# A change to a kernel

A Trainium2 kernel in Tile. Each change is traced through the code before it is run; then its result is given, and at the end why.

## The inputs

From the reference program:

~~~python
D_MODEL = 1024
BATCH = 1
SEQ = 512
DEPTH = 1
GRID_W = 64
CTX_LEN = 256
EPS = 1e-6
MIX_WIDTH = D_MODEL
MLA_HEADS = 8
MLA_NOPE = 64
MLA_ROPE = 32
MLA_V = 64
MLA_Q_RANK = 256
MLA_KV_RANK = 128
MLA_WIDTH = MLA_HEADS * MLA_V
LRU_WIDTH = MIX_WIDTH - MLA_WIDTH
LRU_BLOCKS = 8
LRU_BLOCK = LRU_WIDTH // LRU_BLOCKS
CONV_W = 4
CONV_LEFT = 2
RG_C = 8.0
ROPE_BASE = 10000.0
ROPE_AXIS = MLA_ROPE // 2
ATTN_SCALE = (MLA_NOPE + MLA_ROPE) ** -0.5
Q_BLOCK = 128
COL_Q = 0
COL_KV = COL_Q + MLA_Q_RANK
COL_KR = COL_KV + MLA_KV_RANK
COL_LRU_X = COL_KR + MLA_ROPE
COL_LRU_G = COL_LRU_X + LRU_WIDTH
IN_COLS = COL_LRU_G + LRU_WIDTH
N_EXPERTS = 64
TOP_K = 8
N_GROUPS = 8
TOPK_GROUPS = 4
EXPERT_FF = 256
SHARED_FF = 256
ROUTED_SCALE = 2.5
DISPATCH_BLOCK = 256
kernel_name = "hymba_mla_rglru_moe_dit_layer"
~~~

The reference program's inputs, by name, type and shape:

~~~text
x: float32 [1, 512, 1024]
c: float32 [1, 1024]
ctx: float32 [1, 256, 1024]
c_ctx: float32 [1024]
w_mod: float32 [1, 1024, 6144]
b_mod: float32 [1, 6144]
norm_mix_g: float32 [1, 1024]
w_in: float32 [1, 1024, 1440]
q_norm_g: float32 [1, 256]
w_q_up: float32 [1, 256, 768]
kv_norm_g: float32 [1, 128]
w_kv_up: float32 [1, 128, 1024]
conv_w: float32 [1, 4, 512]
conv_b: float32 [1, 512]
lru_w_a: float32 [1, 2, 8, 64, 64]
lru_b_a: float32 [1, 2, 512]
lru_w_x: float32 [1, 2, 8, 64, 64]
lru_b_x: float32 [1, 2, 512]
lru_lambda: float32 [1, 2, 512]
w_out: float32 [1, 1024, 1024]
norm_ffn_g: float32 [1, 1024]
router_w: float32 [1, 1024, 64]
router_bias: float32 [1, 64]
exp_w_gate: float32 [1, 64, 1024, 256]
exp_w_up: float32 [1, 64, 1024, 256]
exp_w_down: float32 [1, 64, 256, 1024]
sh_w_gate: float32 [1, 1024, 256]
sh_w_up: float32 [1, 1024, 256]
sh_w_down: float32 [1, 256, 1024]
final_norm_g: float32 [1024]
~~~

## The kernel

This version passes the check below. Parts that the changes do not touch are left out, as marked.

~~~python
from contextlib import ExitStack
import concourse.bass as bass
import concourse.tile as tile
from concourse import mybir
from concourse.bass import ds
from concourse.masks import make_identity
F32 = mybir.dt.float32
F32R = mybir.dt.float32r
BF = mybir.dt.bfloat16
I32 = mybir.dt.int32
AF = mybir.ActivationFunctionType
OP = mybir.AluOpType
AX = mybir.AxisListType
PSUM = bass.MemoryType.PSUM
DRAM = bass.MemoryType.DRAM
P = 128
D = 1024
KT = D // P
S = 512
SC = 256
ST = S + SC
NT = S // P
NTA = ST // P
H = 8
NOPE = 64
ROPE = 32
DQK = NOPE + ROPE
QR = 256
KVR = 128
C_KV = QR
C_KR = QR + KVR
C_LX = C_KR + ROPE
LW = 512
C_LG = C_LX + LW
LT = LW // P
E = 64
TOPK = 8
FF = 256
EPS = 1e-6
SCALE = DQK ** -0.5
ROUTED_SCALE = 2.5
CONV_W = 4
GC = (2.0 / 3.141592653589793) ** 0.5
XP = 2 + S + 1 + 2 + SC + 1
UL = XP - 3
UC0 = S + 3
NF = 3
CAPS = ([(128, 128), (128, 64, 32), (128, 64), (128, 32), (128, 29), (128, 20), (128, 13), (128,), (128,), (123,),
         (118,), (113,), (108,), (105,), (64, 32), (64, 32), (64, 31), (64, 29), (64, 27), (64, 26), (64, 24), (64, 23),
         (64, 21), (64, 20), (64, 18), (64, 16), (64, 14), (64, 12), (64, 10), (64, 9)]
        + [(n,) for n in (64, 64, 64, 64, 64, 63, 62, 60, 59, 58, 56, 55, 54, 52, 51, 49, 48, 47, 46, 44, 43, 41, 39,
                          32, 32, 32, 32, 32, 30, 27, 24)] + [(128,)] * NF)
CAPS = [sum(32 if n <= 32 else 64 if n <= 64 else 128 for n in c) for c in CAPS]
NOV = 96
PRI = {
    "fout": 630, "frs": 500, "fsq": 290, "gates_ew": -152, "gates_pe": 133, "lgp": -2, "mod1": 1926,
    "norm1": -105, "norm2": 270, "prep_k": 1088, "prep_q": 812, "qproj": -26, "rope": -235,
    "scan": -1327, "sgu": -27, "small_params": -378, "smul": -125, "split_q": -98, "stage_at": 165,
    "stage_down": 809, "stage_gather": 80, "stage_sel": -470, "stage_trans": 58, "upd": 60, "vproj": 590
}
ENG = {
    "aT": "A", "asq": "D", "fx0": "D", "fx1": "D", "fx2": "P", "fx3": "P", "g0.h": "A", "g0.l": "P",
    "g1.h": "A", "g1.l": "D", "g2.h": "D", "g2.l": "P", "g3.h": "P", "g3.l": "P", "gw.h": "P",
    "gw.l": "P", "h2": "D", "h2T": "A", "hm": "P", "ht0": "D", "ht1": "A", "kr0.h": "P", "kr0.l": "P",
    "kr1.h": "D", "kr1.l": "P", "krh": "A", "krl": "D", "kvn.h": "A", "kvn.l": "D", "l0.h": "A",
    "l0.l": "D", "l1.h": "D", "l1.l": "P", "l2.h": "D", "l2.l": "P", "l3.h": "P", "l3.l": "P",
    "lg1": "P", "lg2": "D", "pk": "A", "pt0": "A", "pt1": "A", "qf": "A", "qn.h": "D", "qn.l": "P",
    "qr": "P", "qr0": "D", "rs": "D", "sT": "A", "sb": "D", "sgT": "A", "sq.h": "A", "sq.l": "D",
    "tb": "D", "u.h": "D", "u.l": "D", "vs": "A", "wk.h": "A", "wk.l": "D", "wkv.h": "P", "wkv.l": "P",
# ... lines 70 to 80 stand in the diff
FAR = 4096
def rope_tables():
    import numpy as np
    n = np.arange(S)
    pos = np.stack([n // 64, n % 64], axis=0).astype(np.float32)
    inv = (np.float32(10000.0) ** (-np.arange(0, 16, 2, dtype=np.float32) / np.float32(16))).astype(np.float32)
    t = np.zeros((64, S), np.float32)
    for a in range(2):
        for half in range(2):
            for j in range(8):
                ang = pos[a] * inv[j]
                r = a * 16 + half * 8 + j
                t[r] = np.cos(ang)
                t[32 + r] = np.sin(ang) * (1.0 if half else -1.0)
    return t
def tile_kernel(tc, x, c, ctx, c_ctx, w_mod, b_mod, norm_mix_g, w_in, q_norm_g, w_q_up, kv_norm_g, w_kv_up,
                conv_w, conv_b, lru_w_a, lru_b_a, lru_w_x, lru_b_x, lru_lambda, w_out, norm_ffn_g,
                router_w, router_bias, exp_w_gate, exp_w_up, exp_w_down, sh_w_gate, sh_w_up, sh_w_down,
                final_norm_g, rope_t, out, caps=None, dbg=None):
    nc = tc.nc
    caps = CAPS if caps is None else caps
    dbg = dbg or {}
    root = ExitStack()
    root.enter_context(tc.manual_schedule(engines={mybir.EngineType.SP}))
    PE, ACT, DVE, POOL, SP = nc.tensor, nc.scalar, nc.vector, nc.gpsimd, nc.sync
    cst = root.enter_context(tc.tile_pool(name="cst", bufs=1))
    dram = root.enter_context(tc.tile_pool(name="dram", bufs=1, space=DRAM))
    h2d = dram.tile([S, D], F32, name="h2d")
    acc = dram.tile([S + P, D], F32, name="acc")
    yd = dram.tile([S * TOPK, D], F32, name="yd")
    def pick(name, default):
        return {"A": ACT, "D": DVE, "P": POOL}[ENG.get(name, default)]
    def cp(name, default, dst, src):
        e = pick(name, default)
        (e.copy if e is ACT else e.tensor_copy)(dst, src)
    def after(ins, other, reason):
        tc.add_manual_dep(ins, other.name, mybir.DependencyInfo(mybir.DependencyClass.Sync, mybir.DependencyReason.DATA),
                          reason=reason)
    def prio(name):
        def deco(f):
            def g(*args, **kw):
                off = PRI.get(name, 0)
                if not off:
                    return f(*args, **kw)
                with tc.high_priority(offset=off):
                    return f(*args, **kw)
            return g
        return deco
    def dump(name, sb, view=None):
        if name in dbg:
            SP.dma_start(dbg[name] if view is None else view(dbg[name]), sb)
    ident = cst.tile([P, P], F32, name="ident")
    make_identity(nc, ident)
    ones = cst.tile([P, P], F32, name="ones")
    DVE.memset(ones, 1.0)
    def rsqrt(pool, dst, src, n, name):
        t = pool.tile([P, n], I32, name=name + "i", bufs=1)
        DVE.tensor_scalar(t, src.bitcast(I32), 1, None, op0=OP.logical_shift_right)
        t2 = pool.tile([P, n], I32, name=name + "j", bufs=1)
        DVE.tensor_scalar(t2, t, -1.0, float(0x5F3759DF), op0=OP.mult, op1=OP.add)
        y = t2.bitcast(F32)
        a = pool.tile([P, n], F32, name=name + "a", bufs=1)
        b = pool.tile([P, n], F32, name=name + "b", bufs=1)
        for it in range(3):
            DVE.tensor_tensor(a, y, y, op=OP.mult)
            DVE.scalar_tensor_tensor(b, a, -0.5, src, op0=OP.mult, op1=OP.mult)
            o = dst
            DVE.scalar_tensor_tensor(o, b, 1.5, y, op0=OP.add, op1=OP.mult)
            y = o
    st_K, st_B, st_A, st_H, st_L, st_P = (ExitStack() for _ in range(6))
    cs2 = st_K.enter_context(tc.tile_pool(name="cs2", bufs=1))
    tab = cs2.tile([P, S], F32, name="tab")
    prow = tab[:, 0:P]
    pcol = cs2.tile([P, 64], F32, name="pcol")
    POOL.memset(prow[0:64], 0.0)
    r0 = 0
    col = {}
    for nm, src, n in (("gmix", norm_mix_g[0].rearrange("(k p) -> k p", p=P), 8),
                       ("qg", q_norm_g[0].rearrange("(k p) -> k p", p=P), 2),
                       ("kvg", kv_norm_g[0].rearrange("(k p) -> k p", p=P), 1),
# ... lines 161 to 184 left out
    DVE.tensor_scalar(cth, cth, 0.5, 0.5, op0=OP.mult, op1=OP.add)
# ... lines 186 to 191 left out
    ps = st_P.enter_context(tc.tile_pool(name="psm", bufs=1, space=PSUM))
    pK = st_K.enter_context(tc.tile_pool(name="pK", bufs=1))
# ... lines 194 to 198 left out
    pB = st_B.enter_context(tc.tile_pool(name="pB", bufs=1))
    pA = st_A.enter_context(tc.tile_pool(name="pA", bufs=1))
    hH = pA.tile([P, KT, ST], F32R, name="hH")
    hL = pA.tile([P, KT, ST], F32R, name="hL")
    pH = st_H.enter_context(tc.tile_pool(name="pH", bufs=1))
# ... lines 204 to 211 left out
    def split(hi, lo, src, name):
        cp(name + ".h", "A", hi, src)
        pick(name + ".l", "D").tensor_tensor(lo, src, hi.bitcast(F32), op=OP.subtract)
# ... lines 215 to 305 left out
    def mm3(p, wt, k, first, last, lat=True, cx=True):
        hv, lv = wt
        for i, (w, m) in enumerate(((hv, hH), (hv, hL), (lv, hH))):
            st, sp = first and i == 0, last and i == 2
# ... lines 310 to 366 left out
    pZ = st_Z.enter_context(tc.tile_pool(name="pZ", bufs=1, side="right"))
    pL = st_L.enter_context(tc.tile_pool(name="pL", bufs=1, side="right"))
# ... lines 369 to 418 left out
    def small_params():
# ... lines 420 to 423 left out
        DVE.tensor_scalar(sm[0], sm[1], 2.0, None, op0=OP.add)
        DVE.reciprocal(sm[2], sm[0])
        DVE.tensor_tensor(sm[0], sm[1], sm[2], op=OP.mult)
        DVE.tensor_tensor(sm[1], sm[0], sm[0], op=OP.mult)
# ... lines 428 to 430 left out
        DVE.scalar_tensor_tensor(sm[2], sm[2], 1.0, sm[0], op0=OP.add, op1=OP.mult)
        DVE.tensor_scalar(sm[3], lam, -1.0, 0.0, op0=OP.mult, op1=OP.max)
        DVE.scalar_tensor_tensor(sm[3], sm[2], 2.0, sm[3], op0=OP.mult, op1=OP.add)
        DVE.tensor_scalar(spp, sm[3], 4.0, None, op0=OP.mult)
# ... lines 435 to 446 left out
    A, B, W = {}, {}, {}
# ... lines 448 to 472 left out
    def gates_ew(i, d, zs):
# ... lines 474 to 483 left out
        DVE.scalar_tensor_tensor(tx, tx, 1.0, us[i], op0=OP.add, op1=OP.mult)
        DVE.scalar_tensor_tensor(w, w, 1.0, ta, op0=OP.add, op1=OP.mult)
        A[i, d], W[i, d], B[i, d] = a, w, tx
# ... lines 487 to 490 left out
    def scan(i, d):
        a, b = A[i, d], B[i, d]
# ... lines 493 to 534 left out
    wg = wtile(C4, 0, "g0")
# ... lines 536 to 559 left out
        DVE.scalar_tensor_tensor(x_, h_, 1.0, x_, op0=OP.add, op1=OP.mult)
# ... lines 561 to 628 left out
    pT = st_T.enter_context(tc.tile_pool(name="pT", bufs=1))
# ... lines 630 to 638 left out
    def vproj(t):
# ... lines 640 to 642 left out
        cp("vs", "A", vsb[:, t].rearrange("p h d -> p (h d)"), p[:, 0:512])
    @prio("prep_kr")
    def prep_kr(i):
        for hh in range(2):
            cp("krh", "A", kHt[i][64:96, hh, :], krF[64:96, :])
            pick("krl", "D").tensor_tensor(kLt[i][64:96, hh, :], krF[64:96, :], kHt[i][64:96, hh, :].bitcast(F32), op=OP.subtract)
    @prio("prep_k")
    def prep_k(i, cx, p):
# ... lines 651 to 654 left out
        for hh in range(2):
            pv_ = p[64 * hh:64 * hh + 64, 0:c1 - c0]
            cp("pk", "A", kh[0:64, hh, c0:c1], pv_)
            DVE.tensor_tensor(kl[0:64, hh, c0:c1], pv_, kh[0:64, hh, c0:c1].bitcast(F32), op=OP.subtract)
    @prio("prep_q")
    def prep_q(i, hh, p, qf, rt, eng):
# ... lines 661 to 664 left out
        cp("qf", "A", qf, p)
        eng.tensor_tensor(rt[64:96, :], qf[64:96, :], tab[64:96, :], op=OP.mult)
        eng.tensor_tensor(qf[64:96, :], qf[96:128, :], tab[96:128, :], op=OP.mult)
        eng.tensor_tensor(qf[64:96, :], qf[64:96, :], rt[64:96, :], op=OP.add)
# ... lines 669 to 702 left out
    ps = st_P.enter_context(tc.tile_pool(name="psa", bufs=1, space=PSUM))
    pT2 = st_T2.enter_context(tc.tile_pool(name="pT2", bufs=1))
# ... lines 705 to 725 left out
        pm = pT2.tile([P, ST], F32, tag="P", name="P", bufs=2)
# ... lines 727 to 729 left out
    def scale(u):
        DVE.reciprocal(SM[u][:, 1:2], SM[u][:, 1:2])
        DVE.tensor_scalar(Pm[u], Pm[u], SM[u][:, 1:2], None, op0=OP.mult)
    @prio("trans")
    def trans(u):
        pt = pT2.tile([P, NTA, P], F32, tag="PT", name="PT", bufs=3)
        for hf in range(2):
# ... lines 737 to 741 left out
            cp(f"pt{hf}", "A", o, p[:, 0:3 * P])
# ... lines 743 to 761 left out
    for n, u in enumerate(units):
# ... lines 763 to 773 left out
        elif n == LT:
# ... lines 775 to 778 left out
            pW0 = root.enter_context(tc.tile_pool(name="pW0", bufs=1, side="right"))
            yH = pW0.tile([P, KT, S], F32R, tag="g0", name="yH")
# ... lines 781 to 801 left out
    pW1 = root.enter_context(tc.tile_pool(name="pW1", bufs=1, side="right"))
# ... lines 803 to 816 left out
    ps = st_X.enter_context(tc.tile_pool(name="pso", bufs=1, space=PSUM))
# ... lines 818 to 823 left out
    pW2 = root.enter_context(tc.tile_pool(name="pW2", bufs=1, side="right"))
    pR = root.enter_context(tc.tile_pool(name="pR", bufs=1))
    pE = root.enter_context(tc.tile_pool(name="pE", bufs=1))
    pO = st_O.enter_context(tc.tile_pool(name="pO", bufs=1))
# ... lines 828 to 830 left out
        return pE.tile([P, n], F32, tag=tag, name=name, bufs=b)
# ... lines 832 to 857 left out
    g2b = pR.tile([P, D], F32, name="g2b")
    brd(g2b, 6)
    jj = pR.tile([P, 8, 8], F32, name="jj")
    POOL.iota(jj, pattern=[[-1, 8], [1, 8]], base=0, channel_multiplier=0, allow_small_or_imprecise_dtypes=True)
    POOL.tensor_scalar(jj, jj, 0.0, None, op0=OP.is_lt)
    jj32 = pR.tile([P, NT, 8, 8], F32, name="jj32")
    POOL.tensor_copy(jj32, jj[:, None].to_broadcast([P, NT, 8, 8]))
    onb = pR.tile([P, P], BF, name="onb")
    POOL.memset(onb, 1.0)
    ltri = pR.tile([P, P], BF, name="ltri")
    POOL.memset(ltri, 1.0)
    POOL.affine_select(out=ltri, in_=ltri, pattern=[[1, P]], compare_op=OP.is_gt, fill=0.0, base=0, channel_multiplier=-1)
    ir = pR.tile([P, P], F32, name="ir")
    POOL.iota(ir, pattern=[[1, P]], base=0, channel_multiplier=0, allow_small_or_imprecise_dtypes=True)
    ic = pR.tile([P, 1], F32, name="ic")
    POOL.iota(ic, pattern=[[0, 1]], base=0, channel_multiplier=1, allow_small_or_imprecise_dtypes=True)
    isf = pR.tile([P, E], F32, name="isf")
    POOL.tensor_scalar(isf, ir[:, 0:E], float(NF), None, op0=OP.is_ge)
    spad = pR.tile([P, 1], F32, name="spad")
    POOL.tensor_scalar(spad, ic, float(S), None, op0=OP.add)
    icf = pR.tile([P, 1], F32, name="icf")
    POOL.tensor_scalar(icf, ic, float(NF), None, op0=OP.is_ge)
    posR = pR.tile([P, NT, E], F32, name="posR")
    V = pR.tile([P, NT, E, 7], BF, name="V")
# ... lines 882 to 909 left out
    DVE.scalar_tensor_tensor(A2, A2, 1.0, gfb, op0=OP.add, op1=OP.mult)
# ... lines 911 to 930 left out
    def tr2(t):
# ... lines 932 to 934 left out
        cp("h2T", "A", h2T[:, :, t * P:(t + 1) * P], p.rearrange("p (k t) -> p k t", k=KT))
# ... lines 936 to 959 left out
    order = ORDER
    GS, DS, NW = (5, 0, 1, 4, 2, 3), (0, 1, 2, 3, 4, 5), 6
# ... lines 962 to 978 left out
    blocks, at = [], 0
    for n, r in enumerate(order):
        if n >= E - LATE:
            assert caps[r] <= P
            at = 0
        for u in range(0, caps[r], 32):
            if at % P == 0:
                b = Blk()
                b.q, b.units, b.dyn, b.late = len(blocks), [], None, False
                blocks.append(b)
            blocks[-1].units.append((n, r, u))
            at += 32
    for b in blocks:
        ns = [u[0] for u in b.units]
        w = 128 if len(set(ns)) == 1 else 64 if len(ns) == 4 and ns[0] == ns[1] and ns[2] == ns[3] else 32
        b.tiles = [(c, min(w, 32 * len(ns) - c)) + b.units[c // 32] for c in range(0, 32 * len(ns), w)]
# ... lines 995 to 1001 left out
    for b in blocks[-LATE:]:
        b.late = True
    loads, seen, last = [], set(), {}
    for b in blocks:
# ... lines 1006 to 1008 left out
        for u in b.units:
            last[u[0]] = b.q
    loads = loads[:2 * NW] + sorted(loads[2 * NW:], key=lambda z: (z[2], z[1] == "d"))
    XS = NX - NW
# ... lines 1013 to 1025 left out
    def load_upto(m):
        while loads:
            n, what, _ = loads[0]
            r = order[n]
            if n > m or r < E - NF and "routed" not in state or n >= NW and last[prev[n]] > state[what]:
                return
            loads.pop(0)
            if n not in eid:
                eid[n] = r - (E - NF) if r >= E - NF else SP.value_load(eids[0:1, r:r + 1], min_val=0, max_val=E - 1)
# ... lines 1035 to 1051 left out
    st_M = ExitStack()
    st_M.enter_context(tc.manual_schedule(engines={mybir.EngineType.PE}))
# ... lines 1054 to 1062 left out
    DVE.tensor_scalar(scr, scr, 0.5, 0.5, op0=OP.mult, op1=OP.add)
# ... lines 1064 to 1071 left out
    DVE.tensor_reduce(m1, selg, axis=AX.X, op=OP.max)
    DVE.tensor_tensor(eq, selg, m1[:, :, None].to_broadcast(G), op=OP.is_equal)
    DVE.scalar_tensor_tensor(se, eq, -1e30, selg, op0=OP.mult, op1=OP.add)
    DVE.tensor_reduce(m2, se, axis=AX.X, op=OP.max)
    DVE.tensor_reduce(cn, eq, axis=AX.X, op=OP.add)
    DVE.tensor_scalar(cn, cn, 1.5, -1e30, op0=OP.is_lt, op1=OP.mult)
    DVE.tensor_tensor(cn, cn, m1, op=OP.add)
    DVE.tensor_tensor(m2, m2, cn, op=OP.max)
    DVE.tensor_tensor(m1, m1, m2, op=OP.add)
# ... lines 1081 to 1086 left out
    DVE.tensor_tensor(gt, gi, go, op=OP.is_gt)
    DVE.tensor_tensor(ge, gi, go, op=OP.is_equal)
    DVE.tensor_tensor(ge, ge, jj32, op=OP.mult)
    DVE.tensor_tensor(gt, gt, ge, op=OP.add)
    DVE.tensor_reduce(cn, eq, axis=AX.X, op=OP.add)
# ... lines 1092 to 1096 left out
        DVE.max(out=m8[:, t, :], in_=sel[:, t, :])
        DVE.match_replace(out=rep[:, t, :], in_to_replace=m8[:, t, :], in_values=sel[:, t, :], imm_value=-3e38)
    ch = pO.tile(T4, BF, name="ch")
    DVE.tensor_tensor(ch, sel, rep, op=OP.not_equal)
# ... lines 1101 to 1107 left out
    key = pO.tile([P, E], F32, name="key")
    kc = pR.tile([P, 4], F32, name="kc")
    DVE.tensor_scalar(key[0:E], pcn[0:E, 0:E], 64.0, 64.0, op0=OP.mult, op1=OP.add)
    DVE.tensor_copy(kc[0:E, 1:2], pcn[0:E, E:E + 1])
    DVE.tensor_tensor(key[0:E], key[0:E], isf[0:E], op=OP.mult)
    DVE.tensor_scalar(kc[0:E, 0:1], kc[0:E, 1:2], 64.0, 64.0, op0=OP.mult, op1=OP.add)
    DVE.tensor_tensor(key[0:E], key[0:E], ir[0:E, 0:E], op=OP.subtract)
    DVE.scalar_tensor_tensor(kc[0:E, 0:1], kc[0:E, 0:1], icf[0:E], ic[0:E], op0=OP.mult, op1=OP.subtract)
    DVE.tensor_scalar(key[0:E], key[0:E], kc[0:E, 0:1], None, op0=OP.is_gt)
    DVE.tensor_reduce(kc[0:E, 2:3], key[0:E], axis=AX.X, op=OP.add)
    perm = pR.tile([P, E], F32, name="perm")
# ... lines 1119 to 1121 left out
    eids = pR.tile([1, E], I32, name="eids")
    DVE.tensor_copy(eids, pe_[0:1, 0:E])
    dump("eids", eids)
    state["routed"] = True
    load_upto(NF)
    ws = se.rearrange("p (t g) j -> p t (g j)", t=NT)
    wsum = pO.tile([P, NT], F32, name="wsum")
    DVE.tensor_tensor(ws, ch, scr, op=OP.mult)
    DVE.tensor_reduce(wsum, ws, axis=AX.X, op=OP.add)
    DVE.reciprocal(wsum, wsum)
    DVE.tensor_scalar(wsum, wsum, ROUTED_SCALE, None, op0=OP.mult)
    DVE.tensor_tensor(ws, ws, wsum[:, :, None].to_broadcast(T4), op=OP.mult)
    ppos = pn("ppos")
    for t in range(NT):
        for t2 in range(t + 1):
            PE.matmul(ppos[:, t * E:(t + 1) * E], ltri if t2 == t else onb, ch[:, t2, :], start=(t2 == 0), stop=(t2 == t))
    pm1 = eq.rearrange("p (t g) j -> p t (g j)", t=NT)
    DVE.scalar_tensor_tensor(pm1.rearrange("p t e -> p (t e)"), ppos[:, 0:NT * E], 1.0,
                             ch.rearrange("p t e -> p (t e)"), op0=OP.add, op1=OP.mult)
    sgu(2, 4, 6)
    sTs = []
    for src in (pm1, ws):
        p = pn("ptr")
        for t in range(NT):
            PE.transpose(p[0:E, t * P:(t + 1) * P], src[:, t, :], ident)
        sTs.append(et("sv", "sT"))
        cp("sT", "A", sTs[-1][0:E, :], p[0:E, :])
    sgu(2, 6, 8)
    def ranked(sT):
        p = pn("ppr")
        for t in range(NT):
            PE.matmul(p[:, t * E:(t + 1) * E], sT[0:E, t * P:(t + 1) * P], perm[0:E], start=True, stop=True)
        return p[:, 0:NT * E].rearrange("p (t e) -> p t e", t=NT)
    def tables(pw_):
        DVE.tensor_scalar(rep, posR, 0.5, None, op0=OP.is_ge)
        cnt = et("sv", "cnt")[:, 0:NT * E]
        for t in range(NT):
            DVE.tensor_tensor_scan(cnt[:, t * E:(t + 1) * E], ones[:, 0:E], rep[:, t, :], 0.0, op0=OP.mult, op1=OP.add)
        DVE.tensor_scalar(V[:, :, :, 3], cnt.rearrange("p (t e) -> p t e", t=NT), -1.0, None, op0=OP.add)
        DVE.tensor_copy(V[:, :, :, 4], pw_)
        DVE.tensor_tensor(rep, pw_, V[:, :, :, 4], op=OP.subtract)
        DVE.tensor_copy(V[:, :, :, 5], rep)
        DVE.tensor_tensor(rep, rep, V[:, :, :, 5], op=OP.subtract)
        DVE.tensor_copy(V[:, :, :, 6], rep)
    pse = None
    @prio("stage_sel")
    def stage_sel(b):
        b.sv = sv = pE.tile([P, NT, P], BF, tag="svb", name="sv", bufs=2)
        if b.rows < P:
            DVE.memset(sv, 0.0)
        for c, w, n, r, u in b.runs:
            col_ = posR[:, :, r] if b.dyn is None else b.dyn[0]
            DVE.tensor_tensor(sv[:, :, c:c + w], iot[:, u:u + w][:, None, :].to_broadcast([P, NT, w]),
                              col_[:, :, None].to_broadcast([P, NT, w]), op=OP.is_equal)
    yw = []
    @prio("stage_gather")
    def stage_gather(b, p=None, c0=0, c1=7):
        if p is None:
            p = pse.tile([P, 512], F32, tag="ix", name="ix", bufs=1)
        for c, w, n, r, u in b.tiles:
            for t in range(NT):
                v = V[:, t, r, c0:c1] if b.dyn is None else b.dyn[1][:, t, :]
                PE.matmul(p[c:c + w, c0:c1], b.sv[:, t, c:c + w], v, start=(t == 0), stop=(t == NT - 1))
        m = b.rows
        if c0 == 0:
            b.tk = tk = pE.tile([P, 1], F32, tag="t1", name="t1", bufs=4)
            b.ix = pE.tile([P, 1], I32, tag="bix", name="bix", bufs=8)
            DVE.tensor_reduce(tk[0:m], p[0:m, 0:3], axis=AX.X, op=OP.add)
            DVE.tensor_scalar(b.ix[0:m], tk[0:m], float(FAR), None, op0=OP.add)
            b.hg = et("hg", "hg")
            POOL.indirect_dma_start(out=b.hg[0:m], out_offset=None, in_=h2d,
                                    in_offset=bass.IndirectOffsetOnAxis(ap=b.ix[0:m, :1], axis=0),
                                    bounds_check=S - 1, oob_is_err=False)
        if c1 == 7:
            b.w = pE.tile([P, 1], F32, tag="bw", name="bw", bufs=8)
            b.iy = pE.tile([P, 1], I32, tag="biy", name="biy", bufs=8)
            if b.late:
                DVE.tensor_scalar(b.iy[0:m], b.tk[0:m], float(FAR), spad[0:m], op0=OP.add, op1=OP.min)
            else:
                t2 = pE.tile([P, 1], F32, tag="t2", name="t2", bufs=2)
                DVE.scalar_tensor_tensor(t2[0:m], b.tk[0:m], float(TOPK), p[0:m, 3:4], op0=OP.mult, op1=OP.add)
# ... lines 1203 to 1209 stand in the diff
    pw_ = ranked(sTs[1])
    ixp = [pn("ix0")]
    stage_gather(blocks[0], ixp[0], 0, 3)
    stage_sel(blocks[1])
    sgu(3, 1, 3)
    smul(2)
    ixp.append(pn("ix1"))
    stage_gather(blocks[1], ixp[1], 0, 3)
    sgu(3, 3, 8)
    tables(pw_)
    smul(3)
    st_O.close()
    st_E2 = ExitStack()
# ... lines 1223 to 1237 stand in the diff
        for i0 in range(0, KT, 4):
            p = pse.tile([P, 512], F32, tag="tr", name="tr", bufs=2)
# ... lines 1240 to 1246 stand in the diff
    def stage_gu(b):
        m = b.rows
        p = pse.tile([P, 512], F32, tag="gu", name="gu", bufs=2)
        for k in range(KT):
            for c, w, n, r, u in b.tiles:
                PE.matmul(p[c:c + w, :], b.hT[:, k, c:c + w], wg[n][:, :, k, :], start=(k == 0), stop=(k == KT - 1))
        b.act = et("act", "act")
        ACT.activation(b.act[0:m], p[0:m, 0:FF], AF.Silu)
        DVE.tensor_tensor(b.act[0:m], b.act[0:m], p[0:m, FF:2 * FF], op=OP.mult)
    @prio("stage_at")
    def stage_at(b):
        m = b.rows
        p = pse.tile([P, 512], F32, tag="at", name="at", bufs=1)
        b.aT = et("aT", "aT")[:, 0:2 * m].rearrange("p (k c) -> p k c", k=2)
        for k in range(2):
            PE.transpose(p[:, k * m:(k + 1) * m], b.act[0:m].rearrange("t (p k) -> t k p", k=2)[:, k, :], ident[0:m, 0:m])
        cp("aT", "A", b.aT, p[:, 0:2 * m].rearrange("p (k c) -> p k c", k=2))
    @prio("stage_down")
    def stage_down(b):
        m = b.rows
        p = pse.tile([P, 1024], F32, tag="dn", name="dn", bufs=1)
        for n0 in range(0, D, 512):
            for k in range(2):
                for c, w, n, r, u in b.tiles:
                    PE.matmul(p[c:c + w, n0:n0 + 512], b.aT[:, k, c:c + w], wd_[n][:, k, n0:n0 + 512],
                              start=(k == 0), stop=(k == 1))
        y = et("y", "y")
        DVE.scalar_tensor_tensor(y[0:m], p[0:m], b.w[0:m], g2b[0:m], op0=OP.mult, op1=OP.mult)
        if b.dyn is not None:
            return y
        if b.late:
            POOL.indirect_dma_start(out=acc, out_offset=bass.IndirectOffsetOnAxis(ap=b.iy[0:m, :1], axis=0),
                                    in_=y[0:m], in_offset=None, bounds_check=S + P - 1, oob_is_err=True, compute_op=OP.add)
            return
        ins = POOL.indirect_dma_start(out=yd, out_offset=bass.IndirectOffsetOnAxis(ap=b.iy[0:m, :1], axis=0),
                                      in_=y[0:m], in_offset=None, bounds_check=S * TOPK - 1, oob_is_err=False).ins
        if yw:
            tc.declare_no_dep(ins, group="yd", reason="every token and choice has a row of its own")
        tc.add_to_no_dep_group("yd", ins)
        yw.append(ins)
    def over_table():
        ccol = pR.tile([P, 8], F32, name="ccol")
        tot = caps
        DVE.memset(ccol, 0.0)
        DVE.tensor_scalar(ccol[0:E, 0:1], ic[0:E], 0.0, float(tot[0]), op0=OP.mult, op1=OP.add)
        for r in range(1, E):
            if tot[r] != tot[r - 1]:
                DVE.tensor_scalar(ccol[0:E, 1:2], ic[0:E], float(r), float(tot[r] - tot[r - 1]), op0=OP.is_ge, op1=OP.mult)
                DVE.tensor_tensor(ccol[0:E, 0:1], ccol[0:E, 0:1], ccol[0:E, 1:2], op=OP.add)
        yield
        pov = pse.tile([P, 512], F32, tag="ix", name="pov", bufs=1)
        PE.matmul(pov[0:E, 0:1], perm[0:E], kc[0:E, 1:2], start=True, stop=True)
        DVE.tensor_tensor(ccol[0:E, 1:2], pov[0:E, 0:1], ccol[0:E, 0:1], op=OP.subtract)
        nb = ccol[0:E, 2:3]
        for j in range(4):
            DVE.tensor_scalar(ccol[0:E, 3:4], ccol[0:E, 1:2], float(j * P), None, op0=OP.is_gt)
            DVE.tensor_tensor(nb, nb, ccol[0:E, 3:4], op=OP.add)
        utri = pR.tile([P, E], F32, name="utri")
        DVE.tensor_scalar(utri[0:E], ir[0:E, 0:E], ic[0:E], None, op0=OP.is_ge)
        yield
        pcu = pse.tile([P, 512], F32, tag="ix", name="pcu", bufs=1)
        PE.matmul(pcu[0:E, 0:1], utri[0:E], nb, start=True, stop=True)
        PE.matmul(pcu[0:1, 1:2], ones[0:E, 0:1], nb, start=True, stop=True)
        cum = ccol[0:E, 4:5]
        DVE.tensor_copy(cum, pcu[0:E, 0:1])
        nov = pR.tile([1, 1], I32, name="nov")
        DVE.tensor_copy(nov, pcu[0:1, 1:2])
        DVE.tensor_tensor(ccol[0:E, 5:6], cum, nb, op=OP.subtract)
        DVE.scalar_tensor_tensor(ccol[0:E, 6:7], ccol[0:E, 5:6], -float(P), ccol[0:E, 0:1], op0=OP.mult, op1=OP.add)
        gA = pR.tile([P, NOV], F32, name="gA")
        gB = pR.tile([P, NOV], F32, name="gB")
        DVE.tensor_scalar(gA[0:E], ir[0:E, 0:NOV], cum, None, op0=OP.is_ge)
        DVE.tensor_scalar(gB[0:E], ir[0:E, 0:NOV], ccol[0:E, 5:6], None, op0=OP.is_ge)
        DVE.tensor_tensor(gB[0:E], gB[0:E], gA[0:E], op=OP.subtract)
        yield
        pot = pse.tile([P, 512], F32, tag="ix", name="pot", bufs=1)
        PE.matmul(pot[0:1, 0:NOV], ones[0:E, 0:1], gA[0:E], start=True, stop=True)
        PE.matmul(pot[:, P:P + NOV], ccol[0:E, 6:7].to_broadcast([E, P]), gB[0:E], start=True, stop=True)
        ovr = pR.tile([1, NOV], I32, name="ovr")
        DVE.tensor_scalar(ovr, pot[0:1, 0:NOV], float(E - 1), None, op0=OP.min)
        obase = pR.tile([P, NOV], F32, name="obase")
        DVE.scalar_tensor_tensor(obase, ir[:, 0:NOV], float(P), pot[:, P:P + NOV], op0=OP.mult, op1=OP.add)
        yield nov, ovr, obase
    NB = len(blocks)
# ... lines 1331 to 1337 stand in the diff
            (t, k), (w, n) = rest.pop(0)
            if w in "sd":
                z = dtile(n, [P, 2, D], "yl")
            else:
                if w == "g":
                    place[n] = gtile(n, [P, 4, D], "yl")
                z = place[n][:, 0:2, :] if w == "g" else place[n][:, 2:4, :]
            ins = SP.dma_start(z, ydv[t, :, k:k + 2, :]).ins
            for y_ in yw:
                after(ins, y_, "rows of all blocks but the last")
            yl[t, k] = z
    def add_pair(t, k):
        x_ = xs[:, t]
        for j in range(2):
            DVE.tensor_tensor(x_, x_, yl[t, k][:, j, :], op=OP.add)
    def shared_load():
        w = dtile(XS, [P, 2, D], "wd_s")
        SP.dma_start(w.rearrange("p k f -> p (k f)"), sh_w_down[0].rearrange("(p k) f -> p (k f)", k=2))
        return w
    def shared_scale():
        for k in range(2):
            DVE.tensor_tensor(wd_s[:, k, :], wd_s[:, k, :], g2b, op=OP.mult)
    def shared_down(t):
        pt = pse.tile([P, 512], F32, tag="at", name="at", bufs=1)
        sT = et("aT", "sgT").rearrange("p (k t) -> p k t", k=2)
        for k in range(2):
            PE.transpose(pt[:, k * P:(k + 1) * P], sga[t].rearrange("t (p k) -> t k p", k=2)[:, k, :], ident)
        cp("sgT", "A", sT, pt[:, 0:FF].rearrange("p (k t) -> p k t", k=2))
        for n0 in range(0, D, 512):
            p = pse.tile([P, 512], F32, tag="gu", name="sd", bufs=2)
# ... lines 1368 to 1378 stand in the diff
        sga[t] = sgk[:, t]
    table = over_table()
    for i, b in enumerate(blocks):
        if i + 1 < NB:
            stage_gu(blocks[i + 1])
        stage_at(b)
        if i + 2 < NB:
            stage_trans(blocks[i + 2])
        if i == 0:
            stage_gather(blocks[LA - 1])
            stage_sel(blocks[LA])
        if i + LA < NB:
            stage_gather(blocks[i + LA])
        if i + LA + 1 < NB:
            stage_sel(blocks[i + LA + 1])
        stage_down(b)
        state["g"], state["d"] = min(i + 1, NB - 1), i
        load_upto(E - 1)
        j = i - last[XS]
        if j == 0:
            xs = gtile(XS, [P, NT, D], "xs")
            wd_s = shared_load()
        elif j == 3:
            shared_scale()
        elif 4 <= j < 4 + NT:
            shared_down(j - 4)
        if i >= NB - LATE - 1:
            assert not loads and j >= 3 + NT, (i, j, loads, last[XS])
            sum_loads(i)
        if i == NB - 2:
            add_pair(0, 0)
            add_pair(0, 2)
# ... lines 1411 to 1417 stand in the diff
    DVE.memset(rz[:, 0:1], 0.0)
    ACT.activation(rz[:, 1:2], rz[:, 0:1], AF.Sqrt)
    ya = [et("hg", "ya") for _ in range(NT)]
    fgb = et("hT", "fgb")
    SP.dma_start(fgb, final_norm_g[None, :].to_broadcast([P, D]))
    for t in range(NT):
        SP.dma_start(ya[t], acc[t * P:(t + 1) * P, :])
    fs = [None]
    p = pse.tile([P, D], F32, tag="dn", name="fs", bufs=1)
    fs.append([p[:, 0:512], p[:, 512:1024]])
    for t in range(2, NT):
        fs.append([pse.tile([P, 512], F32, tag=("tr", "gu")[t % 2], name="fs", bufs=2) for _ in range(2)])
    for t in range(1, NT):
        for k in range(4):
            for h in range(2):
                PE.matmul(fs[t][h], ident, yl[t, k - k % 2][:, k % 2, h * 512:(h + 1) * 512], start=(k == 0), stop=(k == 3))
    add_pair(0, 4)
    add_pair(0, 6)
    for t in range(1, NT):
        add_pair(t, 4)
        add_pair(t, 6)
        for h in range(2):
            x_ = xs[:, t, h * 512:(h + 1) * 512]
            DVE.tensor_tensor(x_, x_, fs[t][h], op=OP.add)
# ... lines 1442 to 1468 stand in the diff
        b = Blk()
        b.rows, b.q, b.tiles, b.runs, b.late = P, 0, [(0, P, -1, 0, 0)], [(0, P, -1, 0, 0)], True
        wdma.clear()
        wg[-1], wd_[-1] = load_gu(es_, E - 1), load_d(es_, E - 1)
        rv = DVE.value_load(ovr[0:1, ds(iv, 1)], min_val=0, max_val=E - 1)
        oc = pE.tile([P, NT], F32, name="oc")
        ov = pE.tile([P, NT, 7], BF, name="ov")
        DVE.tensor_copy(oc, posR[:, :, ds(rv, 1)].rearrange("p t o -> p (t o)"))
        DVE.tensor_copy(ov, V[:, :, ds(rv, 1), :].rearrange("p t o c -> p t (o c)"))
        ob = pE.tile([P, 1], F32, name="ob")
        DVE.tensor_copy(ob, obase[:, ds(iv, 1)])
        DVE.tensor_scalar(oc, oc, ob, None, op0=OP.subtract)
        b.dyn = (oc, ov)
        stage_sel(b)
        stage_gather(b)
        stage_trans(b)
        stage_gu(b)
        stage_at(b)
        y = stage_down(b)
        idb = pE.tile([P, 256], F32, tag="act", name="idb", bufs=2).bitcast(BF)[:, 0:P]
        DVE.tensor_copy(idb, ident)
        for t in range(NT):
            p = pse.tile([P, 512], F32, tag="at", name="pos", bufs=1)
            PE.matmul(p[:, 0:P], b.sv[:, t, :], idb, start=True, stop=True)
            so = et("aT", "so")[:, 0:P]
            DVE.tensor_copy(so, p[:, 0:P])
            for h in range(2):
                z = pse.tile([P, 512], F32, tag="gu", name="pov2", bufs=2)
                x_ = xs[:, t, h * 512:(h + 1) * 512]
# ... lines 1498 to 1504 stand in the diff
_INS = ['x', 'c', 'ctx', 'c_ctx', 'w_mod', 'b_mod', 'norm_mix_g', 'w_in', 'q_norm_g', 'w_q_up', 'kv_norm_g', 'w_kv_up',
        'conv_w', 'conv_b', 'lru_w_a', 'lru_b_a', 'lru_w_x', 'lru_b_x', 'lru_lambda', 'w_out', 'norm_ffn_g',
        'router_w', 'router_bias', 'exp_w_gate', 'exp_w_up', 'exp_w_down', 'sh_w_gate', 'sh_w_up', 'sh_w_down',
        'final_norm_g']
_OUTS = [((1, S, D), 'float32')]
def kernel(**inputs):
    import numpy as _np
    import concourse.bacc as _bacc
    import concourse.tile as _tile
    from concourse import mybir as _mybir
    from concourse.bass_utils import run_bass_kernel_spmd as _run
    nc = _bacc.Bacc("TRN2", target_bir_lowering=False, num_devices=1)
    arrays, args = {}, []
    for name in _INS + ['rope_t']:
        a = rope_tables() if name == 'rope_t' else _np.ascontiguousarray(inputs[name])
        arrays[f"in_{name}_dram"] = a
        args.append(nc.dram_tensor(f"in_{name}_dram", a.shape, _mybir.dt.from_np(a.dtype), kind="ExternalInput").ap())
    for i, (shape, dtype) in enumerate(_OUTS):
        dt = _mybir.dt.from_np(_np.dtype(dtype))
        args.append(nc.dram_tensor(f"out_{i}_dram", shape, dt, kind="ExternalOutput").ap())
    with _tile.TileContext(nc) as tc:
        tile_kernel(tc, *args)
    r = _run(nc, [arrays], core_ids=[0])
    got = tuple(r.results[0][f"out_{i}_dram"] for i in range(len(_OUTS)))
    return got[0]
~~~

## The check

Each version is built for the chip and then run in the instruction-level simulator with its race detector on. The run must end, and the outputs must be finite and agree with the reference within bounds. A version can fail by a data race, a semaphore race, a deadlock, NaN or inf, wrong values, a read of memory that it has not written, or a refusal by the build. The simulator fills memory that was never written with NaN and refuses most reads of bytes that still belong to an earlier tile. Tile gives a tile its slot at its first write; tiles of one tag take their slots in the order in which the code first writes them, while other ready work may be reordered; a deadlock over slots is found when the kernel is built.

## Change 1, to the kernel above

~~~diff
--- before.py
+++ after.py
@@ -70,11 +70,11 @@
     "wo.h": "A", "wo.l": "D", "wq.h": "A", "wq.l": "D", "wqu.h": "D", "wqu.l": "D", "x1": "D",
     "yat.h": "D", "ylr.h": "A", "ylr.l": "P"
 }
-ORDER = [61, 62, 63, 35, 60, 48, 52, 21, 43, 38, 9, 50, 34, 2, 46, 28,
-         53, 29, 47, 59, 27, 22, 41, 36, 16, 24, 39, 40, 1, 25, 4, 19,
-         20, 26, 15, 5, 58, 31, 49, 30, 3, 51, 6, 18, 17, 42, 23, 37,
-         45, 32, 8, 44, 55, 0, 57, 54, 56, 33, 14, 7, 12, 10, 11, 13]
-LATE = 5
+ORDER = [61, 62, 63, 49, 43, 20, 60, 13, 11, 47, 52, 41, 22, 33, 4, 21,
+         24, 38, 55, 8, 37, 42, 6, 51, 31, 30, 54, 53, 5, 23, 26, 39,
+         56, 2, 15, 1, 18, 14, 36, 29, 3, 25, 34, 45, 0, 17, 7, 50,
+         40, 27, 59, 12, 28, 16, 44, 46, 58, 57, 35, 48, 32, 9, 19, 10]
+LATE = 3
 OUTST = 3
 NX = 52
 L0 = 2
@@ -1203,7 +1203,7 @@
                 DVE.tensor_scalar(b.iy[0:m], t2[0:m], float(FAR * TOPK), None, op0=OP.add)
             DVE.tensor_reduce(b.w[0:m], p[0:m, 4:7], axis=AX.X, op=OP.add)
     LA = 4
-    st_M.enter_context(tc.manual_schedule(engines={mybir.EngineType.DVE}))
+    st_M.enter_context(tc.manual_schedule(engines={mybir.EngineType.DVE, mybir.EngineType.Activation}))
     DVE.tensor_copy(posR, ranked(sTs[0]))
     stage_sel(blocks[0])
     sgu(3, 0, 1)
@@ -1223,15 +1223,13 @@
     pE2 = st_E2.enter_context(tc.tile_pool(name="pE2", bufs=1))
     load_upto(NW - 2)
     sgk = pE2.tile([P, NT, FF], F32, name="sgk")
-    for i in range(2):
-        stage_gather(blocks[i], ixp[i], 3, 7)
     st_X.close()
     st_E = ExitStack()
     pse = st_E.enter_context(tc.tile_pool(name="pse", bufs=1, space=PSUM))
     for tag, n, bufs in (("dn", 1024, 1), ("ix", 512, 1), ("at", 512, 1), ("gu", 512, 2), ("tr", 512, 2)):
         pse.tile([P, n], F32, tag=tag, name=tag, bufs=bufs)
     @prio("stage_trans")
-    def stage_trans(b):
+    def stage_trans(b, eng="D"):
         m = b.rows
         flat = et("hT", "hT")
         b.hT = flat[:, 0:KT * m].rearrange("p (k c) -> p k c", c=m)
@@ -1240,7 +1238,7 @@
             for i in range(4):
                 PE.transpose(p[:, i * m:(i + 1) * m], b.hg[0:m, (i0 + i) * P:(i0 + i + 1) * P], ident[0:m, 0:m])
             if i0:
-                cp("ht1", "D", flat[:, i0 * m:(i0 + 4) * m], p[:, :4 * m])
+                cp("ht1", eng, flat[:, i0 * m:(i0 + 4) * m], p[:, :4 * m])
             else:
                 cp("ht0", "A", flat[:, i0 * m:(i0 + 4) * m], p[:, :4 * m])
     @prio("stage_gu")
@@ -1331,7 +1329,7 @@
     load_upto(NW - 1)
     ydv = yd.rearrange("(t p k) f -> t p k f", p=P, k=TOPK)
     pairs = [(t, k) for t in range(NT) for k in range(0, TOPK, 2)]
-    homes = [("s", XS)] + [(w, n) for n in range(E - 5, E) for w in "dgh"]
+    homes = [("s", XS)] + sorted([(w, n) for n in range(E - 5, E) for w in "dgh"], key=lambda z: (last[z[1]], z[1]))
     yl, rest, place = {}, list(zip(pairs, homes)), {}
     def sum_loads(i):
         while rest and (rest[0][1][0] == "s" or last[rest[0][1][1]] <= i):
@@ -1368,11 +1366,13 @@
             for k in range(2):
                 PE.matmul(p, sT[:, k, :], wd_s[:, k, n0:n0 + 512], start=(k == 0), stop=(k == 1))
             ACT.copy(xs[:, t, n0:n0 + 512], p)
-    stage_trans(blocks[0])
+    stage_trans(blocks[0], "A")
+    stage_trans(blocks[1], "A")
     stage_sel(blocks[2])
     stage_gu(blocks[0])
-    stage_trans(blocks[1])
     stage_gather(blocks[2])
+    for i in range(2):
+        stage_gather(blocks[i], None, 3, 7)
     stage_sel(blocks[3])
     for t in range(NT):
         ACT.copy(sgk[:, t], sga[t])
@@ -1411,7 +1411,8 @@
         if i in (10, 12, 14, 16):
             got = next(table)
             nov, ovr, obase = got or (None,) * 3
-    st_M.enter_context(tc.manual_schedule(engines={mybir.EngineType.Activation}))
+        if i == 18:
+            n_ov = nc.values_load(nov[0:1, 0:1], min_val=0, max_val=NOV)
     sf = pR.tile([P, NT], F32, name="sf")
     rf = pR.tile([P, NT], F32, name="rf")
     rz = pR.tile([P, 2], F32, name="rz")
@@ -1442,27 +1443,34 @@
     xo = gtile(E - 5, [P, NT, D], "xo")
     def fsq(t):
         ACT.activation(et("y", "jk"), xs[:, t], AF.Square, accum_out=sf[:, t:t + 1])
-    def fout(t):
-        s_, r_ = sf[:, t:t + 1], rf[:, t:t + 1]
+    def frs(t):
+        s_, r_ = sf[:, t:t + 2], rf[:, t:t + 2]
+        y = pR.tile([P, 2, 2], F32, tag=f"fr{t}", name="fr", bufs=1)
         DVE.tensor_scalar(s_, s_, 1.0 / D, EPS, op0=OP.mult, op1=OP.add)
         if t == 0:
-            DVE.tensor_tensor(s_, s_, rz[:, 1:2], op=OP.max)
-        y = pR.tile([P, 2], F32, tag=f"fr{t}", name="fr", bufs=1)
+            DVE.tensor_scalar(s_, s_, rz[:, 1:2], None, op0=OP.max)
         ACT.activation(r_, s_, AF.Sqrt)
-        DVE.reciprocal(y[:, 0:1], r_)
-        DVE.tensor_tensor(y[:, 1:2], y[:, 0:1], y[:, 0:1], op=OP.mult)
-        DVE.scalar_tensor_tensor(y[:, 1:2], y[:, 1:2], -0.5, s_, op0=OP.mult, op1=OP.mult)
-        DVE.scalar_tensor_tensor(r_, y[:, 1:2], 1.5, y[:, 0:1], op0=OP.add, op1=OP.mult)
-        DVE.scalar_tensor_tensor(xo[:, t], xs[:, t], r_, fgb, op0=OP.mult, op1=OP.mult)
+        DVE.reciprocal(y[:, 0], r_)
+        DVE.tensor_tensor(y[:, 1], y[:, 0], y[:, 0], op=OP.mult)
+        DVE.scalar_tensor_tensor(y[:, 1], y[:, 1], -0.5, s_, op0=OP.mult, op1=OP.mult)
+        DVE.scalar_tensor_tensor(r_, y[:, 1], 1.5, y[:, 0], op0=OP.add, op1=OP.mult)
+    def fout(t):
+        DVE.scalar_tensor_tensor(xo[:, t], xs[:, t], rf[:, t:t + 1], fgb, op0=OP.mult, op1=OP.mult)
         SP.dma_start(out[0, t * P:(t + 1) * P, :], xo[:, t])
-    for t in range(NT):
+    def fadd(t):
         DVE.tensor_tensor(xs[:, t], xs[:, t], ya[t], op=OP.add)
         fsq(t)
-        if t:
-            fout(t - 1)
-    fout(NT - 1)
+    fadd(0)
+    fadd(1)
+    fadd(2)
+    frs(0)
+    fadd(3)
+    fout(0)
+    fout(1)
+    frs(2)
+    fout(2)
+    fout(3)
     st_M.close()
-    n_ov = nc.values_load(nov[0:1, 0:1], min_val=0, max_val=NOV)
     with tc.For_i(0, n_ov, 1) as iv:
         rs_ = SP.value_load(ovr[0:1, ds(iv, 1)], min_val=0, max_val=E - 1)
         es_ = SP.value_load(eids[0:1, ds(rs_, 1)], min_val=0, max_val=E - 1)
@@ -1498,7 +1506,10 @@
                 PE.matmul(z, so, y[:, h * 512:(h + 1) * 512], start=True, stop=True)
                 DVE.tensor_tensor(x_, x_, z, op=OP.add)
             fsq(t)
-            fout(t)
+            if t % 2:
+                frs(t - 1)
+                fout(t - 1)
+                fout(t)
     st_E.close()
     st_E2.close()
     root.close()
~~~

### Trace

1. The hunks, in order.
   - `ORDER` and `LATE = 3`: expert order, block list, load order, and the number of final blocks that add into `acc`.
   - `manual_schedule` with Activation added earlier: ACT order is fixed from before `posR`.
   - The `stage_gather(blocks[i], ixp[i], 3, 7)` loop before `st_X.close()` is removed. It used the earlier PSUM tiles `ix0`/`ix1`.
   - `stage_trans` gets `eng`: the default engine for copy `ht1` out of PSUM `tr`.
   - `homes` is sorted by `last`.
   - The start-up sequence becomes `stage_trans(0)`, `stage_trans(1)`, `stage_sel(2)`, `stage_gu(0)`, `stage_gather(2)`, then `stage_gather(blocks[i], None, 3, 7)` for 0 and 1, then `stage_sel(3)`. Tags: `svb`, `ix`, `t1`, `t2`, `bw`, `biy`.
   - `values_load(nov…)` moves to `i == 18`. The late `manual_schedule` for ACT goes.
   - The tail is split into `frs` on two columns (`fr0`, `fr2`), `fout` and `fadd`. The overflow loop calls `frs` on odd `t`.

2. `ORDER`/`LATE`. The first three entries are still 61, 62, 63, so the NF experts lead. With `LATE = 3`, `n >= 61` takes r = 9, 19, 10. `CAPS` gives (123,) → 128, (64, 29) → 64+32 = 96, and (118,) → 128. The assertion `caps[r] <= P` holds. Each resets `at = 0`, so there are three single-expert blocks, matching `blocks[-LATE:]`. The number of units in the other blocks depends on the order, but their form is set by `b.tiles`. Some load rules stand in lines left out (1006-1008, 1013-1025, 1035-1051), so slot reuse of weights cannot be traced fully here.

3. `homes`. There are 4·4 = 16 pairs and 1 + 5·3 = 16 homes. `sum_loads` pops while `last[...] <= i`, so a list sorted by `last` never blocks an earlier-finished home. The key `(last, n)` leaves "d", "g", "h" of one n in their order because the sort is stable. So `place[n]` is set by "g" before "h" reads it. This closes on `if w == "g": place[n] = gtile(...)`.

4. `ht1`. The ENG table as printed has `ht1: "A"`, and `pick` is `ENG.get(name, default)`, so the table entry wins and `eng` has no effect. ACT reading PSUM and writing SBUF is legal per the Trainium skill's PSUM page. Nothing changes here.

5. Moved gather, PSUM side. With `p is None`, `p = pse.tile([P, 512], ..., tag="ix", bufs=1)`. Matmuls write `p[c:c+w, 3:7]`. Columns 0:3 stay unwritten in this tile. Reads in the `c1 == 7` part are `p[0:m, 3:4]` and `p[0:m, 4:7]`, all written. `b.tk` comes from the first gather. Tag `t1` has 4 slots, and at most tiles tk0, tk1, tk2 are live when `stage_gather(0, None, 3, 7)` reads tk0, so a slot is free for each. That part closes. `V` columns 3..6 are written by `tables(pw_)`, before this point in the code.

6. Moved gather, SBUF selector side. The matmul reads `b.sv[:, t, c:c + w]`. `stage_sel` writes `b.sv = sv = pE.tile([P, NT, P], BF, tag="svb", name="sv", bufs=2)`. The selectors by hand:
   - `stage_sel(blocks[0])`: sv0, slot 0.
   - `stage_sel(blocks[1])`: sv1, slot 1.
   - `stage_sel(blocks[2])`: sv2, needs a slot; slot 0 or 1 must be given back.
   
   Readers of sv0 in the new code are `stage_gather(blocks[0], ixp[0], 0, 3)` and `stage_gather(blocks[0], None, 3, 7)`. Readers of sv1 are `stage_gather(blocks[1], ixp[1], 0, 3)` and `stage_gather(blocks[1], None, 3, 7)`. Each tile is released only after all its accessors. In the old order both second readers stood before `stage_sel(blocks[2])`. In the new order both stand after it. Question: can those second readers run before sv2 is written?

7. PE order. `st_M.enter_context(tc.manual_schedule(engines={mybir.EngineType.PE}))` is in force until `st_M.close()`, so PE follows the written order: gu(0), gather(2), gather(0, 3..7), gather(1, 3..7). Gather(2) reads `b.sv` of block 2:
   - The first write of sv2 (memset or `is_equal`, on DVE) waits for a release of sv0 or sv1.
   - The release of sv0 waits for the matmuls of gather(0, 3..7); that of sv1 for gather(1, 3..7).
   - Those matmuls stand behind the matmuls of gather(2) on PE.
   - Gather(2) waits for sv2.
   
   This is a closed cycle.

8. Could a looser PE order open it, if the manual order were not strict? Tag `ix` has `bufs=1`, and the tiles of one tag are first written in code order: ix of gather(2), then ix of gather(0, 3..7). The first write of gather(2)'s `ix` is a matmul with sv2. The next `ix` cannot be first written until that tile is written and released. So gather(0, 3..7) is behind sv2 by the tag as well, whatever priorities say. DVE gives a third link: DVE is also under manual order, and `stage_sel(blocks[2])` stands before the DVE reads of the gathers' results. No spare slot exists, because `bufs=2` is printed and the diff leaves it alone.

9. Does block 0 truly have a selector read in the second call? `b.dyn` is None, `b.tiles` holds at least one entry, and the loop runs NT = 4 matmuls with `b.sv[:, t, c:c + w]`. The read is unconditional. Slot-deferral does not help: Tile hands out a slot at first write, and both earlier tiles were written before, since the first gathers of blocks 0 and 1 need them.

10. `values_load` at 18. `over_table` is advanced at i = 10, 12, 14, 16. Its fourth `next` yields `nov, ovr, obase`, with `nov` written in the third segment (i = 14). At 18 the name holds the tile. It closes on `DVE.tensor_copy(nov, pcu[0:1, 1:2])`.

11. Tail. `frs(0)` reads `sf[:, 0:2]`, written by `fadd(0)` and `fadd(1)` through `accum_out`; `frs(2)` follows `fadd(2)` and `fadd(3)`. In the loop, `t % 2` calls `frs(t - 1)` after `fsq(t)`. `y[:, 0]` and `y[:, 1]` are [P, 2], matching `s_`. `rz[:, 1:2]` as a [P, 1] fp32 scalar is legal on VectorE. No fault found here.

12. Weighing. The certain fault is the slot cycle over `svb`: sv2 waits for sv0 or sv1, whose last readers wait on PE and on tag `ix` behind the reader of sv2. It does not depend on timing or data, and it is met while the schedule is built, ahead of any run. The remaining places either close or rest on lines left out. The forecast is a deadlock over slots.

Verdict before the run: it deadlocks (chance of passing: 4 in 100).

### Result

The version deadlocked.

~~~text
DeadlockException: Deadlock detected!
Tile sv_3840 (needed by I-3841, InstTensorTensor from kernel.py::1174) is waiting for a slot of tag 'svb' of pool 'pE' (bufs=2); all of that tag's slots are held by sv_3713, sv_3735.
Tile wgu_4022 (needed by I-4023, InstDMACopy from kernel.py::964) is waiting for a slot of tag 'g0' of pool 'pW0' (bufs=1); all of that tag's slots are held by wgu_3483.
If the tiles on a line above must be live at the same time, raise bufs= for their tag or give some of them another tag.
  line 1536, in kernel: with _tile.TileContext(nc) as tc:
~~~

## Trying a fix

Steps 6 to 8 found it: sv_3840 is the selector of block 2, and sv_3713 and sv_3735, of blocks 0 and 1, hold both `svb` slots. The `g0` line is likely a consequence. Repair: put both second readers before `stage_sel(blocks[2])`, still on `pse`, adding no slot.

~~~diff
--- before.py
+++ after.py
@@ -1369,9 +1369,9 @@
     stage_trans(blocks[0], "A")
     stage_trans(blocks[1], "A")
+    for i in range(2):
+        stage_gather(blocks[i], None, 3, 7)
     stage_sel(blocks[2])
     stage_gu(blocks[0])
     stage_gather(blocks[2])
-    for i in range(2):
-        stage_gather(blocks[i], None, 3, 7)
     stage_sel(blocks[3])
     for t in range(NT):
~~~

Both old selectors get their last matmuls before sv2 is first written, so PE, DVE and tag `ix` follow one acyclic order. At most two selectors are live, and tk0 to tk2 fit four `t1` slots. No space is added. The remaining risk is a second fault hidden by the first, in the earlier Activation order or the new weight order, whose slot rules are partly left out. Passing is likely. Chance of passing: 86 in 100.

The patched version passed the check.

The run confirms that block 2's selector no longer waits in a cycle, and the `g0` wait went with it. The patched version was not run on a chip. The patch cures the fault and keeps both gathers on `pse`. It gives up having `stage_gu(blocks[0])` and `stage_gather(blocks[2])` ahead of them on PE. A third `svb` slot is another place to mend, untried, its space not shown.

## Why change 1 failed

A tile's slot is freed only after its last accessor, and an engine under `manual_schedule` takes its work in written order. The first rule is Tile's; the second is set by the code's own PE schedule. Before the change, the 3..7 gathers stood ahead of `stage_sel(blocks[2])`, so each of the first two selectors had its last read before the third was first written.

On a chip. The build stops while the instructions are being ordered, so no program exists and nothing reaches a chip.

The trace in hindsight. Steps 6 and 7 decided it. The refused build bears out step 7's answer to the question in step 6: with both second readers written behind the gather of block 2, neither old selector gives up its slot. The patch puts both readers ahead of `stage_sel(blocks[2])`, which is enough; the third selector itself needs only one of the two slots.

Step 8's link through `ix` holds on the printed `bufs=1`. Step 2 rested on left-out weight-load lines, and the `g0` line of the message is not traced there; the patched version keeps the same `ORDER`, so that order alone does not deadlock. Step 4 relied on the printed `ENG` entry `"ht1": "A"`, which stands. Step 2 misread one entry: counted from 0, `CAPS` gives expert 19 (64, 26), not (64, 29); both round to 64+32 = 96, so its conclusion stands.

To carry over. When a gather is split and its second half is moved later, count the live tiles of its tag against `bufs`. If the new tile finds no free slot, at least one old tile must be able to reach its last access first. That access must not wait for anything that needs the new tile, be it through the written order of an engine under `manual_schedule` or through the slots of another tag.
